# A change to a kernel

A Trainium2 kernel in Tile. Each change is traced through the code before it is run; then its result is given, and at the end why.

## The inputs

From the reference program:

~~~python
D_MODEL = 1024
BATCH = 1
SEQ = 512
DEPTH = 2
N_MIXERS = 4
EXPAND = 2
D_INNER = EXPAND * D_MODEL
EPS = 1e-6
SSD_HEAD_DIM = 64
SSD_HEADS = D_INNER // SSD_HEAD_DIM
SSD_GROUPS = 8
SSD_HPG = SSD_HEADS // SSD_GROUPS
SSD_STATE = 128
SSD_CONV = 5
SSD_CHUNK = 128
SSD_CONV_DIM = D_INNER + 2 * SSD_GROUPS * SSD_STATE
SSD_PROJ = D_INNER + SSD_CONV_DIM + 2 * SSD_HEADS
GLA_HEADS = 4
GLA_DK = D_MODEL // 2 // GLA_HEADS
GLA_DV = D_INNER // GLA_HEADS
GLA_RANK = 16
GLA_NORMALIZER = 16.0
GLA_CHUNK = 64
GLA_QK = GLA_HEADS * GLA_DK
GLA_PROJ = 2 * GLA_QK + 2 * D_INNER + 2 * GLA_RANK
HY_ORDER = 2
HY_SHORT = 3
HY_EMB = 33
HY_BANDS = (HY_EMB - 1) // 2
HY_FFN = 64
HY_INNER = 2
HY_FAST_PCT = 0.3
HY_SLOW_PCT = 1.5
HY_TARGET = 1e-2
HY_PROJ = (HY_ORDER + 2) * D_INNER
HY_FILT = 2 * HY_ORDER * D_INNER
ML_HEADS = 4
ML_DH = D_INNER // ML_HEADS
ML_DK = ML_DH // 2
ML_CONV = 5
ML_CHUNK = 64
ML_PROJ = 3 * D_INNER + 4 * ML_HEADS
~~~

The reference program's inputs, by name, type and shape:

~~~text
x: float32 [1, 512, 1024]
ssd_norm: float32 [1, 1024]
ssd_w_in: float32 [1, 1024, 6208]
ssd_conv_w: float32 [1, 5, 4096]
ssd_conv_b: float32 [1, 4096]
ssd_dt_bias: float32 [1, 2, 32]
ssd_a_log: float32 [1, 2, 32]
ssd_d: float32 [1, 32]
ssd_gnorm: float32 [1, 2048]
ssd_w_out: float32 [1, 2048, 1024]
gla_norm: float32 [1, 1024]
gla_w_in: float32 [1, 1024, 5152]
gla_w_gate: float32 [1, 2, 16, 512]
gla_b_gate: float32 [1, 2, 512]
gla_onorm: float32 [1, 512]
gla_w_out: float32 [1, 2048, 1024]
hy_norm: float32 [0, 1024]
hy_w_in: float32 [0, 1024, 8192]
hy_conv_w: float32 [0, 3, 6144]
hy_conv_b: float32 [0, 6144]
hy_ffn_w_in: float32 [0, 33, 64]
hy_ffn_b_in: float32 [0, 64]
hy_ffn_w_hid: float32 [0, 2, 64, 64]
hy_ffn_b_hid: float32 [0, 2, 64]
hy_ffn_freq: float32 [0, 3, 64]
hy_ffn_w_out: float32 [0, 64, 8192]
hy_d: float32 [0, 2, 2048]
hy_w_out: float32 [0, 2048, 1024]
ml_norm: float32 [0, 1024]
ml_w_in: float32 [0, 1024, 6160]
ml_conv_w: float32 [0, 5, 2048]
ml_conv_b: float32 [0, 2048]
ml_w_q: float32 [0, 4, 512, 256]
ml_w_k: float32 [0, 4, 512, 256]
ml_w_v: float32 [0, 4, 512, 512]
ml_gate_b: float32 [0, 2, 2, 4]
ml_skip: float32 [0, 4, 512]
ml_onorm: float32 [0, 512]
ml_w_out: float32 [0, 2048, 1024]
final_norm: float32 [1024]
~~~

## The kernel

This version passes the check below.

~~~python
from contextlib import ExitStack
import numpy as np
import concourse.bacc as bacc
import concourse.bass as bass
import concourse.tile as tile
from concourse import bass_utils, mybir
from concourse.masks import make_identity
F32 = mybir.dt.float32
F32R = mybir.dt.float32r
U8 = mybir.dt.uint8
AF = mybir.ActivationFunctionType
ALU = mybir.AluOpType
P = 128
L = 512
NT = 4
D = 1024
KD = 8
DI = 2048
EPS = 1e-6
G = 8
X0 = 2048
B0 = 4096
C0 = 5120
DT0 = 6144
GH = 4
GQ0 = 0
GK0 = 512
GV0 = 1024
GZ0 = 3072
GL0 = 5120
RAW_BUFS = 3
SPL_BUFS = 3
LOOK_RAW = 2
LOOK_SPL = 2
class Weights:
    def __init__(self, nc, pool):
        self.nc, self.pool = nc, pool
        self.specs = []
        self.raw = {}
        self.spl = {}
        self.pos = 0
        self.n_raw = 0
        self.n_spl = 0
    def add(self, src, shape, scale=None, pad=None):
        self.specs.append((src, shape, scale, pad))
    def _load(self, i):
        src, (a, b), scale, pad = self.specs[i]
        raw = self.pool.tile([P, 1024], F32, tag="wraw", name=f"wraw{i}", bufs=RAW_BUFS)
        v = raw[:, : a * b].rearrange("p (a b) -> p a b", a=a)
        if pad is None:
            self.nc.sync.dma_start(v, src)
        else:
            self.nc.gpsimd.memset(raw[:, : a * b], 0.0)
            for dst0, s in zip(pad, src):
                self.nc.sync.dma_start(v[:, :, dst0 : dst0 + s.shape[-1]], s)
        self.raw[i] = v
    def _split(self, i):
        nc = self.nc
        _, (a, b), scale, _ = self.specs[i]
        raw = self.raw.pop(i)
        hi = self.pool.tile([P, 1024], F32R, tag="whi", name=f"whi{i}", bufs=SPL_BUFS)
        lo = self.pool.tile([P, 1024], F32R, tag="wlo", name=f"wlo{i}", bufs=SPL_BUFS)
        vh = hi[:, : a * b].rearrange("p (a b) -> p a b", a=a)
        vl = lo[:, : a * b].rearrange("p (a b) -> p a b", a=a)
        if scale is None:
            nc.scalar.copy(vh, raw)
            nc.vector.tensor_tensor(out=vl, in0=raw, in1=vh.bitcast(F32), op=ALU.subtract)
        else:
            for j in range(a):
                g = scale[:, j : j + 1]
                nc.scalar.mul(vh[:, j], raw[:, j], g)
                nc.vector.scalar_tensor_tensor(
                    out=vl[:, j], in0=raw[:, j], scalar=g, in1=vh[:, j].bitcast(F32), op0=ALU.mult, op1=ALU.subtract
                )
        self.spl[i] = (vh, vl)
    def load_ahead(self):
        while self.n_raw < len(self.specs) and self.n_raw <= self.pos + LOOK_RAW:
            self._load(self.n_raw)
            self.n_raw += 1
    def next(self):
        n = len(self.specs)
        while self.n_spl < n and self.n_spl <= self.pos + LOOK_SPL:
            while self.n_raw <= self.n_spl:
                self._load(self.n_raw)
                self.n_raw += 1
            self._split(self.n_spl)
            self.n_spl += 1
        self.load_ahead()
        i = self.pos
        self.pos += 1
        return self.spl.pop(i)
def build(tc, I, out, dbg=None):
    nc = tc.nc
    ctx = ExitStack()
    dbg = dbg or {}
    def dump(name, ap):
        if name in dbg:
            nc.sync.dma_start(dbg[name], ap)
    with ctx:
        cp = ctx.enter_context(tc.tile_pool(name="cp", bufs=1))
        dr = ctx.enter_context(tc.tile_pool(name="dr", bufs=1, space=bass.MemoryType.DRAM))
        ps = ctx.enter_context(tc.tile_pool(name="ps", bufs=1, space=bass.MemoryType.PSUM))
        W = Weights(nc, cp)
        setup = ExitStack()
        ip = setup.enter_context(tc.tile_pool(name="ip", bufs=1))
        def mmb(name):
            return ps.tile([P, 512], F32, tag="mm", name=name, bufs=4)
        def wkb(name):
            return ps.tile([P, 512], F32, tag="wk", name=name, bufs=3)
        def cbb(name):
            return ps.tile([P, 512], F32, tag="cb", name=name, bufs=1)
        def mm3(pt, a, b, first, last):
            nc.tensor.matmul(pt, lhsT=a[0], rhs=b[0], start=first, stop=False)
            nc.tensor.matmul(pt, lhsT=a[0], rhs=b[1], start=False, stop=False)
            nc.tensor.matmul(pt, lhsT=a[1], rhs=b[0], start=False, stop=last)
        def split(hi, lo, src):
            nc.scalar.copy(hi, src)
            nc.vector.tensor_tensor(out=lo, in0=src, in1=hi.bitcast(F32), op=ALU.subtract)
        w_in1, w_out1 = I["ssd_w_in"][0], I["ssd_w_out"][0]
        w_in2, w_out2 = I["gla_w_in"][0], I["gla_w_out"][0]
        h = [cp.tile([P, D], F32, name=f"h{t}") for t in range(NT)]
        nrow = ip.tile([1, D], F32, name="nrow")
        nc.scalar.dma_start(nrow, I["ssd_norm"])
        for t in range(NT):
            nc.sync.dma_start(h[t], I["x"][0, t * P : (t + 1) * P, :])
        nbc2 = cp.tile([P, D], F32, name="nbc2")
        dsk = cp.tile([P, 32], F32, name="dsk")
        stA = ip.tile([P, P], F32, name="stA")
        stB = ip.tile([94, P], F32, name="stB")
        nc.gpsimd.memset(stB, 0.0)
        def small_loads():
            cw = I["ssd_conv_w"][0].rearrange("j (a b) -> j a b", b=P)
            nc.sync.dma_start(stB[92:93, 0:64], I["ssd_dt_bias"].rearrange("o d h -> o (d h)"))
            nc.sync.dma_start(stB[93:94, 0:64], I["ssd_a_log"].rearrange("o d h -> o (d h)"))
            nc.sync.dma_start(stB[0:32], cw[4])
            nc.sync.dma_start(stB[32:64], I["ssd_conv_b"][0].rearrange("(a b) -> a b", b=P))
            nc.sync.dma_start(stB[64:80], I["ssd_gnorm"][0].rearrange("(a b) -> a b", b=P))
            nc.sync.dma_start(stB[80:84], I["gla_onorm"][0].rearrange("(a b) -> a b", b=P))
            nc.sync.dma_start(stB[84:92], I["gla_b_gate"][0].rearrange("d (a b) -> (d a) b", b=P))
            nc.sync.dma_start(stA, cw[0:4].rearrange("j a b -> (j a) b"))
        idn = cp.tile([P, P], F32, name="idn")
        make_identity(nc, idn)
        one = cp.tile([P, P], F32, name="one")
        nc.vector.memset(one, 1.0)
        nhalf = cp.tile([P, 1], F32, name="nhalf")
        nc.vector.memset(nhalf, -0.5)
        ge = cp.tile([P, P], F32, name="ge")
        nc.gpsimd.affine_select(
            out=ge, in_=one, pattern=[[1, P]], compare_op=ALU.is_ge, fill=0.0, base=0, channel_multiplier=-1
        )
        rmf = cp.tile([P, L], F32, name="rmf")
        nc.vector.memset(rmf, 1.0)
        rmb = cp.tile([P, L], F32, name="rmb")
        nc.vector.memset(rmb, 1.0)
        nc.vector.memset(rmf.rearrange("p (c l) -> p c l", l=P)[:, :, 0:1], 0.0)
        nc.vector.memset(rmb.rearrange("p (c l) -> p c l", l=P)[:, :, P - 1 : P], 0.0)
        colA = cp.tile([P, P], F32, name="colA")
        colB = cp.tile([P, 94], F32, name="colB")
        def columns():
            pt = wkb("ptc")
            nc.tensor.transpose(pt[:, 0:94], stB, idn[0:94, 0:94])
            nc.tensor.transpose(pt[:, P : 2 * P], stA, idn)
            nc.scalar.mul(colB[:, 0:64], pt[:, 0:64], 0.5)
            nc.scalar.copy(colB[:, 64:94], pt[:, 64:94])
            nc.scalar.mul(colA, pt[:, P : 2 * P], 0.5)
        gnT, onT, bgT = colB[:, 64:80], colB[:, 80:84], colB[:, 84:92]
        dtbias, alog = colB[0:64, 92:93], colB[0:64, 93:94]
        def cwt(j, a):
            return colA[:, j * 32 + a : j * 32 + a + 1] if j < 4 else colB[:, a : a + 1]
        def cbias(a):
            return colB[:, 32 + a : 33 + a]
        def chan(w, c0, n=P):
            W.add(w[:, c0 : c0 + n].rearrange("(k p) f -> p k f", p=P), (KD, n))
        def tokm(w, c0):
            for kk in range(4):
                W.add(w[kk * 256 : (kk + 1) * 256, c0 : c0 + 512].rearrange("(k p) f -> p k f", p=P), (2, 512))
        def outw(w, r0, scale):
            for hf in range(2):
                for kk in range(2):
                    W.add(
                        w[r0 + kk * 256 : r0 + (kk + 1) * 256, hf * 512 : (hf + 1) * 512].rearrange(
                            "(k p) f -> p k f", p=P
                        ),
                        (2, 512),
                        scale=scale[:, kk * 2 : kk * 2 + 2],
                    )
        for g in range(G):
            if g % 2 == 0:
                tokm(w_in1, (g // 2) * 512)
            if g == 0:
                chan(w_in1, DT0, 64)
            chan(w_in1, B0 + g * P)
            chan(w_in1, C0 + g * P)
            chan(w_in1, X0 + g * 256)
            chan(w_in1, X0 + g * 256 + P)
            if g in (3, 5):
                outw(w_out1, (g // 2 - 1) * 512, gnT[:, 2 * (g - 3) : 2 * (g - 3) + 4])
        outw(w_out1, 2 * 512, gnT[:, 8:12])
        outw(w_out1, 3 * 512, gnT[:, 12:16])
        tokm(w_in2, GV0)
        W.add(
            [w_in2[:, GL0 + 16 * d : GL0 + 16 * (d + 1)].rearrange("(k p) f -> p k f", p=P) for d in range(2)],
            (KD, 64),
            pad=(0, 32),
        )
        for hd in range(GH):
            chan(w_in2, GQ0 + hd * P)
            chan(w_in2, GK0 + hd * P)
            if hd:
                outw(w_out2, (hd - 1) * 512, onT)
            tokm(w_in2, GZ0 + hd * 512)
            if hd + 1 < GH:
                tokm(w_in2, GV0 + (hd + 1) * 512)
        outw(w_out2, 3 * 512, onT)
        uh = cp.tile([P, KD, L], F32R, name="uh")
        ul = cp.tile([P, KD, L], F32R, name="ul")
        def rms(dst, ss, mul, add):
            nc.gpsimd.tensor_scalar(out=dst, in0=ss, scalar1=mul, scalar2=add, op0=ALU.mult, op1=ALU.add)
            nc.gpsimd.tensor_tensor(out=dst, in0=dst, in1=nhalf, op=ALU.pow)
        def norm_T(t, nb, xn):
            sa, sb, sc, rs = (cp.tile([P, 1], F32, tag=f"n{i}", name=f"n{i}", bufs=2) for i in range(4))
            hv = [h[t][:, i * 512 : (i + 1) * 512] for i in range(2)]
            xv = [xn[:, i * 512 : (i + 1) * 512] for i in range(2)]
            nc.scalar.activation(xv[0], hv[0], AF.Square, accum_out=sa)
            nc.gpsimd.tensor_scalar(out=sc, in0=sa, scalar1=1.0 / D, scalar2=EPS, op0=ALU.mult, op1=ALU.add)
            nc.scalar.activation(xv[1], hv[1], AF.Square, accum_out=sb)
            nc.gpsimd.tensor_scalar(out=rs, in0=sb, scalar1=1.0 / D, scalar2=sc, op0=ALU.mult, op1=ALU.add)
            nc.gpsimd.tensor_tensor(out=rs, in0=rs, in1=nhalf, op=ALU.pow)
            for hf in range(2):
                nc.vector.scalar_tensor_tensor(
                    out=xv[hf], in0=hv[hf], scalar=rs, in1=nb[hf], op0=ALU.mult, op1=ALU.mult
                )
                pt = wkb("ptn")
                for k in range(4):
                    nc.tensor.transpose(pt[:, k * P : (k + 1) * P], xv[hf][:, k * P : (k + 1) * P], idn)
                v = pt.rearrange("p (k l) -> p k l", k=4)
                sl = (slice(None), slice(hf * 4, hf * 4 + 4), slice(t * P, (t + 1) * P))
                split(uh[sl], ul[sl], v)
        def proj_ch(m=P):
            wh, wl = W.next()
            pt = mmb("pch")
            for k in range(KD):
                mm3(pt[0:m], (wh[:, k], wl[:, k]), (uh[:, k], ul[:, k]), k == 0, k == KD - 1)
            return pt
        def proj_tok(step=lambda: None):
            pts = [mmb(f"ptk{t}") for t in range(NT)]
            for kk in range(4):
                if kk:
                    step()
                wh, wl = W.next()
                for t in range(NT):
                    sl = slice(t * P, (t + 1) * P)
                    for j in range(2):
                        k = 2 * kk + j
                        mm3(pts[t], (uh[:, k, sl], ul[:, k, sl]), (wh[:, j], wl[:, j]), k == 0, k == KD - 1)
            return pts
        def proj_out(yts, step=lambda: None, done=lambda t, hf: None):
            for hf in range(2):
                pts = [mmb(f"po{t}") for t in range(NT)]
                for kk in range(2):
                    if hf or kk:
                        step()
                    wh, wl = W.next()
                    for t in range(NT):
                        for j in range(2):
                            k = 2 * kk + j
                            mm3(pts[t], yts(k, t), (wh[:, j], wl[:, j]), k == 0, k == 3)
                for t in range(NT):
                    hs = h[t][:, hf * 512 : (hf + 1) * 512]
                    nc.vector.tensor_tensor(out=hs, in0=hs, in1=pts[t], op=ALU.add)
                    done(t, hf)
        nbp = [mmb(f"nb{i}") for i in range(2)]
        for i in range(2):
            nc.tensor.matmul(
                nbp[i], lhsT=one[0:1], rhs=nrow[:, i * 512 : (i + 1) * 512], start=True, stop=True
            )
        W.load_ahead()
        for t in range(NT):
            norm_T(t, [b for b in nbp], ip.tile([P, D], F32, tag="xn", name=f"xn{t}", bufs=2))
        small_loads()
        nc.gpsimd.dma_start(dsk, I["ssd_d"][0].partition_broadcast(P))
        nc.gpsimd.dma_start(nbc2, I["gla_norm"][0].partition_broadcast(P))
        columns()
        dump("uh", uh.bitcast(F32))
        setup.close()
        with tc.tile_pool(name="sp", bufs=1, reuse_waits="tile") as sp:
            TM = {}
            def dt_part():
                pt = proj_ch(64)[0:64]
                def tl(n):
                    return sp.tile([64, L], F32, tag=n, name="d" + n, bufs=4 if n == "xw" else 2)
                v, e, s, q, r = (tl(n) for n in ("th", "et", "wt", "t2", "xw"))
                nc.scalar.activation(v, pt, AF.Identity, bias=dtbias)
                nc.scalar.activation(e, v, AF.Abs)
                nc.scalar.activation(e, e, AF.Exp, scale=-1.0)
                nc.vector.tensor_scalar(out=s, in0=e, scalar1=2.0, scalar2=None, op0=ALU.add)
                nc.vector.reciprocal(s, s)
                nc.vector.tensor_tensor(out=s, in0=s, in1=e, op=ALU.mult)
                nc.vector.tensor_tensor(out=q, in0=s, in1=s, op=ALU.mult)
                nc.vector.tensor_scalar(
                    out=r, in0=q, scalar1=2.0 / 13, scalar2=2.0 / 11, op0=ALU.mult, op1=ALU.add
                )
                nc.vector.tensor_tensor(out=r, in0=r, in1=q, op=ALU.mult)
                for c in (9, 7, 5, 3):
                    nc.vector.scalar_tensor_tensor(
                        out=r, in0=r, scalar=2.0 / c, in1=q, op0=ALU.add, op1=ALU.mult
                    )
                nc.vector.scalar_tensor_tensor(out=r, in0=r, scalar=2.0, in1=s, op0=ALU.add, op1=ALU.mult)
                nc.vector.scalar_tensor_tensor(out=v, in0=v, scalar=0.0, in1=r, op0=ALU.max, op1=ALU.add)
                ea = sp.tile([64, 1], F32, name="ea")
                nc.scalar.activation(ea, alog, AF.Exp)
                la = e
                nc.vector.tensor_scalar(out=la, in0=v, scalar1=ea, scalar2=-1.0, op0=ALU.mult, op1=ALU.mult)
                cum = q
                nc.vector.tensor_tensor_scan(
                    out=cum[0:32], data0=rmf[0:32], data1=la[0:32], initial=0.0, op0=ALU.mult, op1=ALU.add
                )
                nc.vector.tensor_tensor_scan(
                    out=cum[32:64, ::-1], data0=rmb[32:64, ::-1], data1=la[32:64, ::-1], initial=0.0,
                    op0=ALU.mult, op1=ALU.add,
                )
                cumd = dr.tile([G, 4, 8, P], F32, name="cumd")
                for cc in range(4):
                    for d in range(2):
                        nc.gpsimd.dma_start(
                            cumd[:, cc, 4 * d : 4 * d + 4], cum[32 * d : 32 * d + 32, cc * P : (cc + 1) * P]
                        )
                TM["cumd"] = cumd
                pt = wkb("ptd")
                pv = pt.rearrange("p (c k r) -> p c k r", c=4, k=2)
                for c in range(4):
                    nc.tensor.transpose(pv[:, c, 0], v[:, c * P : (c + 1) * P], idn[0:64, 0:64])
                    nc.tensor.transpose(pv[:, c, 1], cum[:, c * P : (c + 1) * P], idn[0:64, 0:64])
                dc = sp.tile([P, 4, 2, 64], F32, name="dc")
                nc.scalar.copy(dc, pv)
                dump("dt", v)
                dump("cum", cum)
                tot = sp.tile([64, 4], F32, name="tot")
                nc.vector.tensor_copy(tot[0:32], cum[0:32].rearrange("p (c l) -> p c l", l=P)[:, :, P - 1])
                nc.vector.tensor_copy(tot[32:64], cum[32:64].rearrange("p (c l) -> p c l", l=P)[:, :, 0])
                rr = sp.tile([64, 4, 64], F32, tag="y", name="rr", bufs=3)
                nc.vector.tensor_tensor(
                    out=rr,
                    in0=idn[0:64, 0:64].unsqueeze(1).to_broadcast([64, 4, 64]),
                    in1=tot.unsqueeze(2).to_broadcast([64, 4, 64]),
                    op=ALU.mult,
                )
                pt = wkb("ptt")
                nc.tensor.matmul(pt[:, 0:256], lhsT=one[0:64], rhs=rr.rearrange("p a b -> p (a b)"), start=True, stop=True)
                totb = sp.tile([P, 4, 64], F32, tag="y", name="totb", bufs=3)
                nc.scalar.copy(totb, pt[:, 0:256].rearrange("p (a b) -> p a b", a=4))
                dt, cu = dc[:, :, 0], dc[:, :, 1]
                diff = sp.tile([P, 4, 32], F32, name="diff")
                nc.vector.tensor_tensor(out=diff, in0=cu[:, :, 32:64], in1=cu[:, :, 0:32], op=ALU.subtract)
                ncb = sp.tile([P, 4, 32], F32, name="ncb")
                nc.vector.tensor_scalar(out=ncb, in0=cu[:, :, 32:64], scalar1=-1.0, scalar2=None, op0=ALU.mult)
                dlt = sp.tile([P, 4, 32], F32, name="dlt")
                nc.vector.tensor_tensor(out=dlt, in0=dt[:, :, 0:32], in1=dt[:, :, 32:64], op=ALU.subtract)
                ex = sp.tile([P, 4, 64], F32, name="ex")
                nc.scalar.activation(ex, cu, AF.Exp)
                ww = sp.tile([P, 4, 64], F32, name="ww")
                nc.vector.tensor_tensor(out=ww, in0=totb, in1=cu, op=ALU.subtract)
                nc.scalar.activation(ww, ww, AF.Exp)
                nc.vector.tensor_tensor(out=ww, in0=ww, in1=dt, op=ALU.mult)
                dec = sp.tile([P, 3, 2, 32], F32, name="dec")
                for j in (1, 2):
                    nc.scalar.activation(dec[:, j, 0], totb[:, j, 0:32], AF.Exp)
                    nc.scalar.activation(dec[:, j, 1], totb[:, 3 - j, 32:64], AF.Exp)
                TM.update(dt=dt, diff=diff, ncb=ncb, dlt=dlt, ex=ex, ww=ww, dec=dec)
            def conv_silu(pt, a, tag):
                cv = sp.tile([P, L], F32, tag=tag, name=f"cv{a}", bufs=2)
                th = sp.tile([P, L], F32, tag="th", name=f"th{a}", bufs=2)
                nc.scalar.activation(cv, pt, AF.Identity, bias=cbias(a), scale=cwt(2, a))
                for j in (1, 3, 0, 4):
                    s = j - 2
                    o0, o1 = max(0, -s), L - max(0, s)
                    nc.vector.scalar_tensor_tensor(
                        out=cv[:, o0:o1], in0=pt[:, o0 + s : o1 + s], scalar=cwt(j, a), in1=cv[:, o0:o1],
                        op0=ALU.mult, op1=ALU.add,
                    )
                nc.scalar.activation(th, cv, AF.Tanh)
                nc.vector.scalar_tensor_tensor(out=cv, in0=th, scalar=1.0, in1=cv, op0=ALU.add, op1=ALU.mult)
                return cv
            def proj_group(g, step):
                b = conv_silu(proj_ch(), 16 + g, "bch")
                step()
                c = conv_silu(proj_ch(), 24 + g, "cch")
                step()
                x0 = conv_silu(proj_ch(), 2 * g, "xch")
                step()
                x1 = conv_silu(proj_ch(), 2 * g + 1, "xch")
                dump(f"b{g}", b)
                dump(f"x{g}", x0)
                return b, c, x0, x1
            def z_gate(pts, pool, n):
                zs = []
                for t in range(NT):
                    z = pool.tile([P, 512], F32, tag="zs", name=f"zs{t}", bufs=n)
                    nc.scalar.activation(z, pts[t], AF.Tanh, scale=0.5)
                    nc.vector.scalar_tensor_tensor(
                        out=z, in0=z, scalar=1.0, in1=pts[t], op0=ALU.add, op1=ALU.mult
                    )
                    zs.append(z)
                return zs
            yT = {}
            def scan_group(g, bcx, zs):
                b, c, x0, x1 = bcx
                hs = slice(4 * g, 4 * g + 4)
                ex, ww, dec = TM["ex"], TM["ww"], TM["dec"]
                csl = [slice(cc * P, (cc + 1) * P) for cc in range(4)]
                def flat(t, d):
                    return t[:, d].rearrange("p a b -> p (a b)")
                bcs = {}
                def load_bc(cc):
                    bct = sp.tile([P, 2, 4, P], F32, tag="bct", name="bct", bufs=2)
                    nc.gpsimd.dma_start(
                        bct.rearrange("p d r l -> p (d r l)"),
                        TM["cumd"][g, cc].rearrange("a l -> (a l)").partition_broadcast(P),
                    )
                    bcs[cc] = bct
                load_bc(0)
                load_bc(1)
                xt = sp.tile([P, 4, 256], F32, tag="xt", name=f"xt{g}", bufs=2)
                for half in range(2):
                    pt = wkb("ptx")
                    for q in range(2):
                        for f, xx in enumerate((x0, x1)):
                            cc = half * 2 + q
                            nc.tensor.transpose(pt[:, q * 256 + f * P : q * 256 + (f + 1) * P], xx[:, csl[cc]], idn)
                    nc.scalar.copy(xt[:, 2 * half : 2 * half + 2], pt.rearrange("p (a b) -> p a b", a=2))
                bt = sp.tile([P, 4, P], F32, tag="bt", name=f"bt{g}", bufs=2)
                pt = wkb("ptb")
                for cc in range(4):
                    nc.tensor.transpose(pt[:, csl[cc]], b[:, csl[cc]], idn)
                nc.scalar.copy(bt, pt.rearrange("p (a b) -> p a b", a=4))
                cb = cbb("cb")
                for cc in range(4):
                    nc.tensor.matmul(cb[:, csl[cc]], lhsT=b[:, csl[cc]], rhs=c[:, csl[cc]], start=True, stop=True)
                yield
                dg = sp.tile([P, 4], F32, tag="dg", name="dg", bufs=2)
                jk = sp.tile([P, P], F32, tag="jk", name="jk", bufs=2)
                for cc in range(4):
                    nc.vector.scalar_tensor_tensor(
                        out=jk, in0=cb[:, csl[cc]], scalar=1.0, in1=idn, op0=ALU.mult, op1=ALU.mult,
                        accum_out=dg[:, cc : cc + 1],
                    )
                coef = sp.tile([P, 4, 4], F32, tag="coef", name="coef", bufs=2)
                nc.vector.tensor_tensor(
                    out=coef, in0=TM["dt"][:, :, 32 + 4 * g : 36 + 4 * g],
                    in1=dg.unsqueeze(2).to_broadcast([P, 4, 4]), op=ALU.mult,
                )
                nc.vector.tensor_tensor(
                    out=coef, in0=coef, in1=dsk[:, hs].unsqueeze(1).to_broadcast([P, 4, 4]), op=ALU.add
                )
                yh = sp.tile([P, 2, L], F32R, tag="yh", name=f"yh{g}", bufs=3)
                yl = sp.tile([P, 2, L], F32R, tag="yl", name=f"yl{g}", bufs=3)
                yT[g] = (yh, yl)
                ms, ys, S, xw = {}, {}, [], {}
                def wx(cc):
                    t = sp.tile([P, 2, 4, 64], F32, tag="xw", name=f"xw{cc}", bufs=4)
                    lo, hi = (0 if cc < 3 else 1), (2 if cc > 0 else 1)
                    wv = ww[:, cc].rearrange("p (d r) -> p d r", d=2)[:, lo:hi, hs]
                    n = hi - lo
                    nc.vector.tensor_tensor(
                        out=t[:, lo:hi],
                        in0=xt[:, cc].rearrange("p (r q) -> p r q", r=4).unsqueeze(1).to_broadcast([P, n, 4, 64]),
                        in1=wv.unsqueeze(3).to_broadcast([P, n, 4, 64]),
                        op=ALU.mult,
                    )
                    xw[cc] = t
                def states():
                    for j in range(3):
                        if j < 2:
                            wx(j)
                            wx(3 - j)
                        pt = wkb("pts")
                        nc.tensor.matmul(pt[:, 0:256], lhsT=bt[:, j], rhs=flat(xw[j], 0), start=True, stop=True)
                        nc.tensor.matmul(
                            pt[:, 256:512], lhsT=bt[:, 3 - j], rhs=flat(xw[3 - j], 1), start=True, stop=True
                        )
                        s = sp.tile([P, 2, 4, 64], F32, tag="st", name=f"st{j}", bufs=4)
                        pv = pt.rearrange("p (d r q) -> p d r q", d=2, r=4)
                        if j == 0:
                            nc.scalar.copy(s, pv)
                        else:
                            nc.vector.tensor_tensor(
                                out=s, in0=S[-1], in1=dec[:, j, :, hs].unsqueeze(3).to_broadcast([P, 2, 4, 64]),
                                op=ALU.mult,
                            )
                            nc.vector.tensor_tensor(out=s, in0=s, in1=pv, op=ALU.add)
                        S.append(s)
                def weights(cc):
                    bct = bcs.pop(cc)
                    et = sp.tile([P, 4, P], F32, tag="et", name="et", bufs=2)
                    wt = sp.tile([P, 4, P], F32, tag="wt", name="wt", bufs=2)
                    for r in range(4):
                        hh = 4 * g + r
                        nc.vector.scalar_tensor_tensor(
                            out=et[:, r], in0=bct[:, 0, r], scalar=TM["diff"][:, cc, hh : hh + 1], in1=bct[:, 1, r],
                            op0=ALU.add, op1=ALU.min,
                        )
                        nc.scalar.activation(et[:, r], et[:, r], AF.Exp, bias=TM["ncb"][:, cc, hh : hh + 1])
                        nc.scalar.activation(
                            wt[:, r], ge, AF.Identity, scale=TM["dlt"][:, cc, hh : hh + 1],
                            bias=TM["dt"][:, cc, 32 + hh : 33 + hh],
                        )
                    nc.vector.tensor_tensor(out=et, in0=et, in1=wt, op=ALU.mult)
                    nc.vector.tensor_tensor(
                        out=et, in0=et, in1=cb[:, csl[cc]].unsqueeze(1).to_broadcast([P, 4, P]), op=ALU.mult
                    )
                    ms[cc] = et
                    if cc < 2:
                        load_bc(cc + 2)
                def outputs(cc):
                    sl, et = csl[cc], ms.pop(cc)
                    pi = wkb("pti")
                    lo, hi = (0 if cc > 0 else 1), (2 if cc < 3 else 1)
                    if lo == 0:
                        nc.tensor.matmul(pi[:, 0:256], lhsT=c[:, sl], rhs=flat(S[cc - 1], 0), start=True, stop=True)
                    if hi == 2:
                        nc.tensor.matmul(pi[:, 256:512], lhsT=c[:, sl], rhs=flat(S[2 - cc], 1), start=True, stop=True)
                    n = hi - lo
                    t2 = sp.tile([P, 2, 4, 64], F32, tag="t2", name="t2", bufs=2)
                    ev = ex[:, cc].rearrange("p (d r) -> p d r", d=2)[:, lo:hi, hs]
                    nc.vector.tensor_tensor(
                        out=t2[:, lo:hi],
                        in0=pi.rearrange("p (d r q) -> p d r q", d=2, r=4)[:, lo:hi],
                        in1=ev.unsqueeze(3).to_broadcast([P, n, 4, 64]),
                        op=ALU.mult,
                    )
                    xc = sp.tile([P, 256], F32, tag="xc", name="xc", bufs=2)
                    for r in range(4):
                        q = slice(r * 64, (r + 1) * 64)
                        nc.scalar.mul(xc[:, q], xt[:, cc, q], coef[:, cc, r : r + 1])
                    py = wkb("pyi")
                    for r in range(4):
                        nc.tensor.matmul(
                            py[:, r * 64 : (r + 1) * 64], lhsT=et[:, r], rhs=xt[:, cc, r * 64 : (r + 1) * 64],
                            start=True, stop=True,
                        )
                    y = sp.tile([P, 256], F32, tag="y", name="y", bufs=3)
                    for i, d in enumerate(range(lo, hi)):
                        nc.vector.tensor_tensor(out=y, in0=xc if i == 0 else y, in1=flat(t2, d), op=ALU.add)
                    nc.vector.tensor_tensor(out=y, in0=y, in1=py[:, 0:256], op=ALU.add)
                    gz = zs[cc][:, (g % 2) * 256 : (g % 2 + 1) * 256]
                    nc.vector.tensor_tensor(out=y, in0=y, in1=gz, op=ALU.mult)
                    ss = sp.tile([P, 1], F32, tag="ss", name="ss", bufs=3)
                    rs = sp.tile([P, 1], F32, tag="rs", name="rs", bufs=3)
                    nc.scalar.activation(xc, y, AF.Square, scale=1.0 / 16, accum_out=ss)
                    rms(rs, ss, 1.0, 4 * EPS)
                    nc.scalar.mul(y, y, rs)
                    ys[cc] = y
                def transposed(half):
                    pt = wkb("pty")
                    for q in range(2):
                        y = ys.pop(2 * half + q)
                        for f in range(2):
                            nc.tensor.transpose(
                                pt[:, (f * 2 + q) * P : (f * 2 + q + 1) * P], y[:, f * P : (f + 1) * P], idn
                            )
                    ls = slice(half * 256, (half + 1) * 256)
                    split(yh[:, :, ls], yl[:, :, ls], pt.rearrange("p (f l) -> p f l", f=2))
                weights(0)
                yield
                states()
                yield
                weights(1)
                yield
                outputs(0)
                yield
                weights(2)
                yield
                outputs(1)
                yield
                weights(3)
                yield
                transposed(0)
                outputs(2)
                yield
                outputs(3)
                yield
                transposed(1)
            def yts1(pr):
                def f(k, t):
                    yh, yl = yT[2 * pr + k // 2]
                    sl = slice(t * P, (t + 1) * P)
                    return yh[:, k % 2, sl], yl[:, k % 2, sl]
                return f
            zs = {}
            grp = {}
            for g in range(G + 1):
                it = iter(scan_group(g - 1, grp.pop(g - 1), zs[(g - 1) // 2])) if g else iter(())
                left = [10, 4 * ((g % 2 == 0 and g < G) + (g < G) + (g in (3, 5, 8)))]
                def step():
                    n = -(-left[0] // max(left[1], 1))
                    left[0] -= n
                    left[1] -= 1
                    for _ in range(n):
                        next(it, None)
                if g < G:
                    if g % 2 == 0:
                        zs[g // 2] = z_gate(proj_tok(step), sp, 6)
                        step()
                    if g == 0:
                        dt_part()
                    grp[g] = proj_group(g, step)
                    step()
                if g in (3, 5, 8):
                    proj_out(yts1(g // 2 - 1 if g < 8 else 2), step)
                for _ in it:
                    pass
            proj_out(yts1(3))
        for t in range(NT):
            dump(f"h1_{t}", h[t])
        with tc.tile_pool(name="gp", bufs=1, reuse_waits="tile") as gp:
            nb2 = gp.tile([P, 4, D], F32, tag="big", name="nb2")
            n2 = [nbc2[:, i * 512 : (i + 1) * 512] for i in range(2)]
            wg = gp.tile([64, 512], F32, tag="gy", name="wg", bufs=2)
            for d in range(2):
                nc.gpsimd.dma_start(wg[32 * d : 32 * d + 16], I["gla_w_gate"][0, d])
            mk3 = gp.tile([P, P], F32, name="mk3")
            nc.vector.tensor_tensor(out=mk3, in0=one, in1=idn, op=ALU.add)
            lef = gp.tile([P, P], F32, tag="xx0", name="lef")
            nc.vector.tensor_tensor(out=lef, in0=mk3, in1=ge, op=ALU.subtract)
            mle = gp.tile([P, P], U8, name="mle")
            nc.vector.tensor_scalar(out=mle, in0=lef, scalar1=0.5, scalar2=None, op0=ALU.is_gt)
            for t in range(NT):
                norm_T(t, n2, nb2[:, t])
            def v_part(pts):
                vs = []
                for t in range(NT):
                    vh = gp.tile([P, 512], F32R, tag="vh", name="vh", bufs=5)
                    vl = gp.tile([P, 512], F32R, tag="vl", name="vl", bufs=5)
                    split(vh, vl, pts[t])
                    vs.append((vh, vl))
                return vs
            lgc = gp.tile([P, 8, L], F32, tag="big", name="lgc")
            def gates():
                pt = proj_ch(64)
                gl = gp.tile([64, L], F32, tag="bds", name="gl")
                nc.scalar.copy(gl, pt[0:64])
                ab = []
                for i in range(8):
                    d, hd = i // 4, i % 4
                    pt = wkb("ptg")
                    nc.tensor.matmul(
                        pt, lhsT=wg[32 * d : 32 * d + 16, hd * P : (hd + 1) * P], rhs=gl[32 * d : 32 * d + 16],
                        start=True, stop=True,
                    )
                    a = gp.tile([P, L], F32, tag=f"sc{i}", name=f"ab{i}")
                    nc.scalar.activation(a, pt, AF.Abs, bias=bgT[:, i : i + 1])
                    nc.vector.tensor_scalar(
                        out=lgc[:, i], in0=pt, scalar1=bgT[:, i : i + 1], scalar2=0.0, op0=ALU.add, op1=ALU.min
                    )
                    nc.scalar.activation(a, a, AF.Exp, scale=-1.0)
                    ab.append(a)
                for i in range(8):
                    nc.scalar.activation(ab[i], ab[i], AF.Ln, bias=1.0)
                for i in range(8):
                    a = ab[i]
                    nc.vector.tensor_tensor(out=a, in0=lgc[:, i], in1=a, op=ALU.subtract)
                    if i < 4:
                        nc.vector.tensor_tensor_scan(
                            out=lgc[:, i], data0=rmf, data1=a, initial=0.0, op0=ALU.mult, op1=ALU.add
                        )
                    else:
                        nc.vector.tensor_tensor_scan(
                            out=lgc[:, i, ::-1], data0=rmb[:, ::-1], data1=a[:, ::-1], initial=0.0,
                            op0=ALU.mult, op1=ALU.add,
                        )
            def b4(t):
                return t.rearrange("p (c l) -> p c l", l=P)
            def qk_part(hd):
                q = gp.tile([P, L], F32, tag="q", name=f"q{hd}", bufs=1)
                k = gp.tile([P, L], F32, tag="k", name=f"k{hd}", bufs=1)
                nc.scalar.mul(q, proj_ch(), float(P) ** -0.5)
                nc.scalar.copy(k, proj_ch())
                return q, k
            def att_part(hd, q, k):
                res = []
                q4, k4 = b4(q), b4(k)
                for d in range(2):
                    cu = b4(lgc[:, d * 4 + hd])
                    im, it = ((63, P - 1), (64, 0))[d]
                    qb, kb = (slice(1, 4), slice(0, 3)) if d == 0 else (slice(0, 3), slice(1, 4))
                    cm = gp.tile([P, 4, P], F32, tag="cm", name="cm", bufs=1)
                    ee = gp.tile([P, 4, P], F32, tag="ee", name="ee", bufs=2)
                    sc = [gp.tile([P, 4, P], F32, tag=f"sc{d * 4 + i}", name=f"sc{d * 4 + i}") for i in range(4)]
                    xx = gp.tile([P, 2, P], F32, tag=f"xx{d}", name="xx")
                    qm, km, qt, kt = sc
                    s16 = 1.0 / 16
                    eT = gp.tile([P, 4], F32, tag=f"eT{d}", name="eT", bufs=2)
                    nc.scalar.activation(eT, cu[:, :, it], AF.Exp, scale=s16)
                    nc.vector.tensor_tensor(
                        out=cm, in0=cu, in1=cu[:, :, im : im + 1].to_broadcast([P, 4, P]), op=ALU.subtract
                    )
                    nc.scalar.activation(ee, cm, AF.Exp, scale=s16)
                    nc.vector.tensor_tensor(out=qm, in0=ee, in1=q4, op=ALU.mult)
                    nc.scalar.activation(ee, cm, AF.Exp, scale=-s16)
                    nc.vector.tensor_tensor(out=km, in0=ee, in1=k4, op=ALU.mult)
                    e3 = gp.tile([P, 4, P], F32, tag="ee", name="e3", bufs=2)
                    nc.scalar.activation(e3[:, qb], cu[:, qb], AF.Exp, scale=s16)
                    if d == 0:
                        nc.vector.tensor_tensor(out=qt[:, 0:2], in0=e3[:, 1:3], in1=q4[:, 1:3], op=ALU.mult)
                        nc.vector.tensor_tensor(out=qt[:, 3], in0=e3[:, 3], in1=q4[:, 3], op=ALU.mult)
                        nc.scalar.mul(qt[:, 2], qt[:, 3], eT[:, 2:3])
                        nc.scalar.mul(xx, qt[:, 1:3], eT[:, 1:2])
                    else:
                        nc.vector.tensor_tensor(out=qt[:, 0], in0=e3[:, 0], in1=q4[:, 0], op=ALU.mult)
                        nc.vector.tensor_tensor(out=qt[:, 2:4], in0=e3[:, 1:3], in1=q4[:, 1:3], op=ALU.mult)
                        nc.scalar.mul(qt[:, 1], qt[:, 0], eT[:, 1:2])
                        nc.scalar.mul(xx, qt[:, 1:3], eT[:, 2:3])
                    nc.vector.tensor_tensor(
                        out=cm[:, kb], in0=cu[:, kb, it : it + 1].to_broadcast([P, 3, P]), in1=cu[:, kb], op=ALU.subtract
                    )
                    nc.scalar.activation(cm[:, kb], cm[:, kb], AF.Exp, scale=s16)
                    nc.vector.tensor_tensor(out=kt[:, kb], in0=cm[:, kb], in1=k4[:, kb], op=ALU.mult)
                    res.append((qm, km, qt, kt, xx))
                (qmf, kmf, qtf, ktf, xf), (qmb, kmb, qtb, ktb, xb) = res
                def fl(t):
                    return t.rearrange("p a b -> p (a b)")
                bd = cbb("bd")
                for J in range(4):
                    nc.tensor.matmul(bd[:, J * P : (J + 1) * P], lhsT=kmb[:, J], rhs=qmb[:, J], start=True, stop=True)
                bds = gp.tile([P, 4, P], F32, tag="bds", name="bds")
                nc.vector.tensor_tensor(
                    out=bds, in0=b4(bd), in1=mk3.unsqueeze(1).to_broadcast([P, 4, P]), op=ALU.mult
                )
                att = []
                for J in range(4):
                    pt = wkb("pta")
                    nc.tensor.matmul(pt[:, J * P : (J + 1) * P], lhsT=kmf[:, J], rhs=qmf[:, J], start=True, stop=True)
                    mm = lambda a, bb, l, r: nc.tensor.matmul(
                        pt[:, a * P : bb * P], lhsT=l, rhs=r, start=True, stop=True
                    )
                    if J == 0:
                        mm(1, 2, ktf[:, 0], qtf[:, 0])
                        mm(2, 4, ktf[:, 0], fl(xf))
                    elif J == 1:
                        mm(0, 1, ktb[:, 1], qtb[:, 0])
                        mm(2, 4, ktf[:, 1], fl(qtf[:, 1:3]))
                    elif J == 2:
                        mm(0, 2, ktb[:, 2], fl(qtb[:, 1:3]))
                        mm(3, 4, ktf[:, 2], qtf[:, 3])
                    else:
                        mm(0, 2, ktb[:, 3], fl(xb))
                        mm(2, 3, ktb[:, 3], qtb[:, 3])
                    nc.vector.copy_predicated(out=pt[:, J * P : (J + 1) * P], mask=mle, data=bds[:, J])
                    ah = gp.tile([P, L], F32R, tag="ah", name="ah", bufs=4)
                    al = gp.tile([P, L], F32R, tag="al", name="al", bufs=4)
                    split(ah, al, pt)
                    att.append((ah, al))
                return att
            yg = {}
            def o_part(hd, att, vs, zs):
                yh = gp.tile([P, 4, L], F32R, tag="gyh", name=f"gyh{hd}")
                yl = gp.tile([P, 4, L], F32R, tag="gyl", name=f"gyl{hd}")
                yg[hd] = (yh, yl)
                ys = {}
                def trans(t):
                    y = ys.pop(t)
                    sl = slice(t * P, (t + 1) * P)
                    pt = wkb("ptyg")
                    for f in range(4):
                        nc.tensor.transpose(pt[:, f * P : (f + 1) * P], y[:, f * P : (f + 1) * P], idn)
                    split(yh[:, :, sl], yl[:, :, sl], b4(pt))
                for t in range(NT):
                    sl = slice(t * P, (t + 1) * P)
                    po = wkb("pto")
                    for J in range(4):
                        ah, al = att[J]
                        mm3(po, (ah[:, sl], al[:, sl]), vs[J], J == 0, J == 3)
                    y = gp.tile([P, 512], F32, tag="gy", name="gy", bufs=2)
                    ss = gp.tile([P, 1], F32, tag="ss", name="ss", bufs=3)
                    rs = gp.tile([P, 1], F32, tag="rs", name="rs", bufs=3)
                    nc.scalar.activation(y, po, AF.Square, accum_out=ss)
                    rms(rs, ss, 1.0 / 128, 4 * EPS)
                    nc.vector.scalar_tensor_tensor(out=y, in0=po, scalar=rs, in1=zs[t], op0=ALU.mult, op1=ALU.mult)
                    ys[t] = y
                    if t:
                        trans(t - 1)
                trans(NT - 1)
            def yts2(hd):
                def f(k, t):
                    yh, yl = yg[hd]
                    sl = slice(t * P, (t + 1) * P)
                    return yh[:, k, sl], yl[:, k, sl]
                return f
            vs = v_part(proj_tok())
            gates()
            for hd in range(GH):
                q, k = qk_part(hd)
                att = att_part(hd, q, k)
                if hd:
                    proj_out(yts2(hd - 1))
                zs = z_gate(proj_tok(), gp, 5)
                o_part(hd, att, vs, zs)
                if hd + 1 < GH:
                    vs = v_part(proj_tok())
            nb3 = gp.tile([P, 4, D], F32, tag="big", name="nb3")
            nc.gpsimd.dma_start(nb3[:, 0], I["final_norm"].partition_broadcast(P))
            part = {}
            def final(t, hf):
                hs = h[t][:, hf * 512 : (hf + 1) * 512]
                nb = nb3[:, 0, hf * 512 : (hf + 1) * 512]
                ss = gp.tile([P, 1], F32, tag="ss", name="ss", bufs=3)
                if hf == 0:
                    o = gp.tile([P, 512], F32, tag=f"sc{t}", name=f"o{t}")
                    se = gp.tile([P, 1], F32, tag=f"se{t}", name=f"se{t}")
                    nc.scalar.activation(o, hs, AF.Square, accum_out=ss)
                    nc.gpsimd.tensor_scalar(out=se, in0=ss, scalar1=1.0 / D, scalar2=EPS, op0=ALU.mult, op1=ALU.add)
                    nc.vector.tensor_tensor(out=o, in0=hs, in1=nb, op=ALU.mult)
                    part[t] = (o, se)
                    return
                o, se = part[t]
                o2 = gp.tile([P, 512], F32, tag=f"sc{4 + t}", name=f"o2{t}")
                rs = gp.tile([P, 1], F32, tag="rs", name="rs", bufs=3)
                nc.scalar.activation(o2, hs, AF.Square, accum_out=ss)
                nc.gpsimd.tensor_scalar(out=rs, in0=ss, scalar1=1.0 / D, scalar2=se, op0=ALU.mult, op1=ALU.add)
                nc.gpsimd.tensor_tensor(out=rs, in0=rs, in1=nhalf, op=ALU.pow)
                nc.vector.scalar_tensor_tensor(out=o2, in0=hs, scalar=rs, in1=nb, op0=ALU.mult, op1=ALU.mult)
                nc.sync.dma_start(out[0, t * P : (t + 1) * P, 512:1024], o2)
                nc.scalar.mul(o, o, rs)
                nc.scalar.dma_start(out[0, t * P : (t + 1) * P, 0:512], o)
            proj_out(yts2(GH - 1), done=final)
NAMES = (
    "x", "ssd_norm", "ssd_w_in", "ssd_conv_w", "ssd_conv_b", "ssd_dt_bias", "ssd_a_log", "ssd_d", "ssd_gnorm",
    "ssd_w_out", "gla_norm", "gla_w_in", "gla_w_gate", "gla_b_gate", "gla_onorm", "gla_w_out", "final_norm",
)
def kernel(**inputs):
    arrs = {n: np.ascontiguousarray(np.asarray(inputs[n])) for n in NAMES}
    nc = bacc.Bacc("TRN2", target_bir_lowering=False, num_devices=1)
    aps = {
        n: nc.dram_tensor(f"in_{n}_dram", a.shape, mybir.dt.from_np(a.dtype), kind="ExternalInput").ap()
        for n, a in arrs.items()
    }
    o = nc.dram_tensor("out_dram", (1, L, D), F32, kind="ExternalOutput").ap()
    with tile.TileContext(nc) as tc:
        build(tc, aps, o)
    res = bass_utils.run_bass_kernel_spmd(nc, [{f"in_{n}_dram": a for n, a in arrs.items()}], core_ids=[0])
    return np.asarray(res.results[0]["out_dram"])
~~~

## The check

Each version is built for the chip and then run in the instruction-level simulator with its race detector on. The run must end, and the outputs must be finite and agree with the reference within bounds. A version can fail by a data race, a semaphore race, a deadlock, NaN or inf, wrong values, a read of memory that it has not written, or a refusal by the build. The simulator fills memory that was never written with NaN and refuses most reads of bytes that still belong to an earlier tile. Tile gives a tile its slot at its first write; tiles of one tag take their slots in the order in which the code first writes them, while other ready work may be reordered; a deadlock over slots is found when the kernel is built. The race detector takes semaphore waits and drains, with what follows from them, as order. Queue order serves between TensorE's matmuls and transposes, except in the row-tile case below; on another engine it does not order a compute instruction's write after an earlier compute instruction's read, whatever the distance. It also counts as data races, when nothing orders them, two engines on one PSUM bank and 32-partition quadrant, reads included; two matmuls from different row tiles of one tiling mode into one bank and quadrant; and two Pool instructions in which different Q7 cores both read or both write the same 16 partitions, the cores being counted from each operand's start partition. A wait on an engine's compute instruction covers its earlier compute instructions. Most reads of SBUF or PSUM bytes last written under another tensor's name are refused, padding included.

## Change 1, to the kernel above

~~~diff
--- before.py
+++ after.py
@@ -148,6 +148,8 @@
         nc.gpsimd.affine_select(
             out=ge, in_=one, pattern=[[1, P]], compare_op=ALU.is_ge, fill=0.0, base=0, channel_multiplier=-1
         )
+        mlt = cp.tile([P, P], U8, name="mlt")
+        nc.vector.tensor_scalar(out=mlt, in0=ge, scalar1=0.5, scalar2=None, op0=ALU.is_lt)
         rmf = cp.tile([P, L], F32, name="rmf")
         nc.vector.memset(rmf, 1.0)
         rmb = cp.tile([P, L], F32, name="rmb")
@@ -288,8 +290,8 @@
             def dt_part():
                 pt = proj_ch(64)[0:64]
                 def tl(n):
-                    return sp.tile([64, L], F32, tag=n, name="d" + n, bufs=4 if n == "xw" else 2)
-                v, e, s, q, r = (tl(n) for n in ("th", "et", "wt", "t2", "xw"))
+                    return sp.tile([64, L], F32, tag=n, name="d" + n, bufs=4 if n in ("xw", "st") else 2)
+                v, e, s, q, r = (tl(n) for n in ("th", "st", "xch", "t2", "xw"))
                 nc.scalar.activation(v, pt, AF.Identity, bias=dtbias)
                 nc.scalar.activation(e, v, AF.Abs)
                 nc.scalar.activation(e, e, AF.Exp, scale=-1.0)
@@ -350,12 +352,10 @@
                 totb = sp.tile([P, 4, 64], F32, tag="y", name="totb", bufs=3)
                 nc.scalar.copy(totb, pt[:, 0:256].rearrange("p (a b) -> p a b", a=4))
                 dt, cu = dc[:, :, 0], dc[:, :, 1]
-                diff = sp.tile([P, 4, 32], F32, name="diff")
-                nc.vector.tensor_tensor(out=diff, in0=cu[:, :, 32:64], in1=cu[:, :, 0:32], op=ALU.subtract)
-                ncb = sp.tile([P, 4, 32], F32, name="ncb")
-                nc.vector.tensor_scalar(out=ncb, in0=cu[:, :, 32:64], scalar1=-1.0, scalar2=None, op0=ALU.mult)
-                dlt = sp.tile([P, 4, 32], F32, name="dlt")
-                nc.vector.tensor_tensor(out=dlt, in0=dt[:, :, 0:32], in1=dt[:, :, 32:64], op=ALU.subtract)
+                eb = sp.tile([P, 4, 64], F32, name="eb")
+                nc.vector.tensor_scalar(out=eb, in0=dt, scalar1=1e-38, scalar2=None, op0=ALU.max)
+                nc.scalar.activation(eb, eb, AF.Ln)
+                nc.vector.tensor_tensor(out=eb, in0=eb, in1=cu, op=ALU.subtract)
                 ex = sp.tile([P, 4, 64], F32, name="ex")
                 nc.scalar.activation(ex, cu, AF.Exp)
                 ww = sp.tile([P, 4, 64], F32, name="ww")
@@ -366,7 +366,7 @@
                 for j in (1, 2):
                     nc.scalar.activation(dec[:, j, 0], totb[:, j, 0:32], AF.Exp)
                     nc.scalar.activation(dec[:, j, 1], totb[:, 3 - j, 32:64], AF.Exp)
-                TM.update(dt=dt, diff=diff, ncb=ncb, dlt=dlt, ex=ex, ww=ww, dec=dec)
+                TM.update(dt=dt, eb=eb, ex=ex, ww=ww, dec=dec)
             def conv_silu(pt, a, tag):
                 cv = sp.tile([P, L], F32, tag=tag, name=f"cv{a}", bufs=2)
                 th = sp.tile([P, L], F32, tag="th", name=f"th{a}", bufs=2)
@@ -412,7 +412,7 @@
                     return t[:, d].rearrange("p a b -> p (a b)")
                 bcs = {}
                 def load_bc(cc):
-                    bct = sp.tile([P, 2, 4, P], F32, tag="bct", name="bct", bufs=2)
+                    bct = sp.tile([P, 2, 4, P], F32, tag="bct", name="bct", bufs=4)
                     nc.gpsimd.dma_start(
                         bct.rearrange("p d r l -> p (d r l)"),
                         TM["cumd"][g, cc].rearrange("a l -> (a l)").partition_broadcast(P),
@@ -491,20 +491,16 @@
                         S.append(s)
                 def weights(cc):
                     bct = bcs.pop(cc)
-                    et = sp.tile([P, 4, P], F32, tag="et", name="et", bufs=2)
-                    wt = sp.tile([P, 4, P], F32, tag="wt", name="wt", bufs=2)
-                    for r in range(4):
-                        hh = 4 * g + r
-                        nc.vector.scalar_tensor_tensor(
-                            out=et[:, r], in0=bct[:, 0, r], scalar=TM["diff"][:, cc, hh : hh + 1], in1=bct[:, 1, r],
-                            op0=ALU.add, op1=ALU.min,
-                        )
-                        nc.scalar.activation(et[:, r], et[:, r], AF.Exp, bias=TM["ncb"][:, cc, hh : hh + 1])
-                        nc.scalar.activation(
-                            wt[:, r], ge, AF.Identity, scale=TM["dlt"][:, cc, hh : hh + 1],
-                            bias=TM["dt"][:, cc, 32 + hh : 33 + hh],
-                        )
-                    nc.vector.tensor_tensor(out=et, in0=et, in1=wt, op=ALU.mult)
+                    for d in range(2):
+                        for r in range(4):
+                            i = d * 32 + 4 * g + r
+                            nc.scalar.activation(
+                                bct[:, d, r], bct[:, d, r], AF.Exp, bias=TM["eb"][:, cc, i : i + 1]
+                            )
+                    et = bct[:, 0]
+                    nc.vector.copy_predicated(
+                        out=et, mask=mlt.unsqueeze(1).to_broadcast([P, 4, P]), data=bct[:, 1]
+                    )
                     nc.vector.tensor_tensor(
                         out=et, in0=et, in1=cb[:, csl[cc]].unsqueeze(1).to_broadcast([P, 4, P]), op=ALU.mult
                     )
@@ -618,7 +614,7 @@
             wg = gp.tile([64, 512], F32, tag="gy", name="wg", bufs=2)
             for d in range(2):
                 nc.gpsimd.dma_start(wg[32 * d : 32 * d + 16], I["gla_w_gate"][0, d])
-            mk3 = gp.tile([P, P], F32, name="mk3")
+            mk3 = one
             nc.vector.tensor_tensor(out=mk3, in0=one, in1=idn, op=ALU.add)
             lef = gp.tile([P, P], F32, tag="xx0", name="lef")
             nc.vector.tensor_tensor(out=lef, in0=mk3, in1=ge, op=ALU.subtract)
~~~

### Trace

1. Hunks in order.
- a. New `mlt`, [128,128] U8 in `cp`, written by VectorE from `ge` with `is_lt` 0.5.
- b. In `dt_part`, `e` moves from tag "et" to "st" (bufs 4), and `s` from "wt" to "xch" (bufs 2).
- c. `diff`, `ncb`, `dlt` are replaced by `eb` [128,4,64] = Ln(max(dt,1e-38)) − cu.
- d. `TM` carries `eb`.
- e. Tag "bct" goes from 2 to 4 bufs.
- f. `weights`: eight in-place Exp on `bct[:, d, r]` with bias `eb`, `et = bct[:, 0]`, one `copy_predicated` with a broadcast mask. Tags "et" and "wt" vanish.
- g. `mk3` aliases `one`, which is overwritten in place with one + idn.

2. `mlt`. `affine_select` with `pattern=[[1, P]]`, `channel_multiplier=-1`, `is_ge` gives ge[p,l] = 1 where l − p ≥ 0. So `mlt` is 1 where l < p. A U8 output in SBUF from `tensor_scalar` on VectorE is a 1-byte write outside PSUM. The line writes all 128×128 bytes, after `ge`, before any read.

3. Tags in `dt_part`. Do the buf counts agree and the slots come free? "st" is declared `bufs=4` in `states`, and `tl` now gives 4. "xch" is `bufs=2` in `conv_silu`, and `tl` gives 2. `e` (alias `la`) is last read by the two scans. `s` is last read by the `scalar=2.0, in1=s` line. Both reads lie inside `dt_part`, which runs at g = 0 before `proj_group(0)` writes `x0`, `x1` and before any `states`. So `s` holds xch slot 0, `x0` takes slot 1, and `x1` waits only on `s`'s release, which depends on nothing later.

4. Space, per partition. "bct" is 2·4·128·4 = 4096 B a slot, so +8192. "et" and "wt" were 2048 B × 2 each, −8192. `diff`, `ncb`, `dlt` at 512 B each give −1536, and `eb` gives +1024. "st" slots were 2·4·64·4 = 2048 B and "xch" 2048 B, equal to `e` and `s`. `mlt` adds 128 B, and `gp` loses 512 B. The net is a small shrink in both phases.

5. "bct" slots. `et` now lives in `bct`, so bct(cc) is held until the `py` matmuls of `outputs(cc)`. Program order in one group: load 0, load 1, weights(0), load 2, weights(1), load 3, outputs(0), weights(2), outputs(1), weights(3), outputs(2), outputs(3). Four tiles are live at load 3, matching bufs = 4. `for _ in it: pass` drains the generator before the next group's `load_bc(0)`, so each new tile waits on readers earlier in the program. No cycle forms.

6. Meaning of the operands. `cumd[g, cc, 4d + r]` holds the cumulative sum for head 4g + r, direction d, broadcast to all partitions. So bct[p,d,r,l] = cum_d[l]. `eb[:, cc, i]` with i = d·32 + 4g + r is ln(dt_d[p]) − cum_d[p]. For g = 0, d = 0, i runs 0..3. For g = 3, d = 1, 44..47. For g = 7, d = 1, 60..63, inside 64. The activation yields dt_d[p]·exp(cum_d[l] − cum_d[p]).

7. Selected values. For l ≥ p, `et` keeps direction 0, and for l < p `copy_predicated` takes direction 1. The old code gave exp(min(cumf[l] − cumf[p], cumb[l] − cumb[p])) times dt_f where `ge` = 1 and dt_b elsewhere. `la = -dt·exp(alog)` is never positive. The forward sum falls with l, so cumf[l] − cumf[p] ≤ 0 for l ≥ p while the backward difference is ≥ 0 there. The min picked forward on that side and backward on the other. The kept entries agree with the old ones up to the Ln and Exp rounding.

8. Does the removed `op1=ALU.min` guard anything? It was the only clamp before the Exp. Now `nc.scalar.activation(bct[:, d, r], bct[:, d, r], AF.Exp, bias=...)` runs on the full 128×128 square for each direction. For d = 0, l = 0, p = 127 the argument is cumf[0] − cumf[127] + ln dt[127] = exp(alog)·(sum of dt over positions 1..127) + ln dt. For d = 1, l = 127, p = 0 the mirror holds. fp32 exp overflows above about 88.7.

9. Size of the argument. Overflow needs exp(alog) × mean dt above about 0.7 over one chunk. `setup_inputs` is not printed, so the drawn `ssd_a_log` and `ssd_dt_bias` are not known. The printed lines form dt as softplus of a projection of normalised rows plus a bias. With exp(alog) = 1 and mean dt 0.7 (softplus near 0) the sum is 127 × 0.7 ≈ 89, at the edge. With exp(alog) = 16, mean dt 0.045 is enough. There are 64 head-directions × 4 chunks = 256 sums, and one suffices. An overflow to +inf in the discarded triangle is likely.

10. Does the inf reach an output? bct[:, 0] can hold inf only where l < p, which is where `mlt` = 1. `copy_predicated` overwrites those entries with bct[:, 1], whose argument is ≤ ln dt there. bct[:, 1] can hold inf only where l > p, which the mask does not copy. A predicated copy selects and does not multiply, so no inf·0 arises. `et` is finite before the multiply by `cb`, and bct[:, 1] is not read again. The inf stays on the way: it is written by the activation and is present in both operands of the `copy_predicated`. The failure list counts inf on the way.

11. `eb` itself. 1e-38 is below the smallest normal fp32 (1.18e-38), but it matters only if dt is 0, which needs e = exp(−|v|) to underflow with v very negative. That is unlikely. `dc` is fully written by `nc.scalar.copy(dc, pv)` before `eb` reads it. Ln between Exps costs table loads only; the Trainium skill, "ScalarE: Activation LUTs", says the back end places a load before each activation that needs one.

12. Legality of `copy_predicated`. `out`, `data` and `mask` are in SBUF, all starting at partition 0, which meets the equal-start condition in the Trainium skill, "VectorE: DVE Perf Modes". The mask has a zero step in its middle dimension. The Trainium skill does not say whether this instruction accepts that, so a small chance of build refusal remains. `out` is bytes 0–2047 of the tile and `data` 2048–4095, disjoint.

13. Ordering in `weights`. DMA write, ScalarE in-place writes, VectorE update and TensorE read all name the one tile `bct`, so Tile's RAW/WAR tracking supplies each wait. The removed `et` and `wt` tiles take only their own waits away.

14. `mk3 = one`. The readers of `one` are `affine_select`, the `nbp` matmuls and the `ptt` matmul, all earlier in the program. After the overwrite only `lef` and `bds` read it, and both want one + idn.

15. Weighing. Slots, space, indices and the kept values close. The build meets the broadcast mask first, but nothing printed shows a refusal. The unclamped Exp of steps 8 and 9 overflows on any schedule if one chunk's decay exceeds about 88.7, first possible at g = 0, `weights(0)`. A pass needs either mild inputs or tolerance of an inf that is later overwritten. The forecast is inf on the way, in the Exp over `bct`.

Verdict before the run: it produces NaN or inf (chance of passing: 30 in 100).

### Result

The version produced NaN or inf.

~~~text
NonfiniteError: dt.float32@bct_1582_set+384:[[1024, 128], [1, 128]]_acted has 987 nonfinite elements, 6.024169921875%
~~~

## Trying a fix

Steps 8 to 10 found this: offset 384 is `bct[:, 0, 3]`, the forward direction with r = 3, where the unclamped Exp left 987 of 16384 elements nonfinite. A repair can bound the argument beforehand; capping `bct` at `cu[p]` leaves kept entries unchanged and serves both directions.

~~~diff
--- before.py
+++ after.py
@@ -367,5 +367,5 @@
                     nc.scalar.activation(dec[:, j, 0], totb[:, j, 0:32], AF.Exp)
                     nc.scalar.activation(dec[:, j, 1], totb[:, 3 - j, 32:64], AF.Exp)
-                TM.update(dt=dt, eb=eb, ex=ex, ww=ww, dec=dec)
+                TM.update(dt=dt, cu=cu, eb=eb, ex=ex, ww=ww, dec=dec)
             def conv_silu(pt, a, tag):
                 cv = sp.tile([P, L], F32, tag=tag, name=f"cv{a}", bufs=2)
@@ -492,4 +492,8 @@
                 def weights(cc):
                     bct = bcs.pop(cc)
+                    cv = TM["cu"][:, cc].rearrange("p (d r) -> p d r", d=2)[:, :, hs]
+                    nc.vector.tensor_tensor(
+                        out=bct, in0=bct, in1=cv.unsqueeze(3).to_broadcast([P, 2, 4, P]), op=ALU.min
+                    )
                     for d in range(2):
                         for r in range(4):
~~~

After the min, cum[l] is at most cum[p], so the Exp argument is at most about ln dt[p] and cannot overflow. Both scans are monotone, so the selected triangles keep their values. `cu` is a view of `dc`, which `TM["dt"]` already keeps live, so no space is added. The broadcast follows the pattern used for `ex`. What remains is a second fault hidden until now, in the masked copy or in the rounding of `eb`; a pass is likely. Chance of passing: 87 in 100.

The patched version passed the check.

The run confirms that capping `bct` at `cu[p]` removes the overflow; the patched version was not run on a chip. The patch cures the fault. It gives up a little of the change: one more VectorE `min` over `bct` per `weights` call, on which all eight Exps wait. A per-head `tensor_scalar` that adds `eb` and applies a constant upper bound, before an Exp without bias, would also serve.

## Why change 1 failed

The message shows that a nonfinite activation result stops the run, even where a later instruction would overwrite it. In the earlier kernel `op1=ALU.min`, followed by the bias `ncb`, held the argument at or below zero.

By the code, the overflowed entries are overwritten or unselected before the multiply by `cb`, so likely only the checker objects; not run on a chip.

The trace in hindsight. Steps 8 and 10 decided it: the one spotted the unclamped Exp, the other followed the inf to the activation's output and counted it as a failure although masked. Step 9 rested on the unprinted `setup_inputs` and a guess at `ssd_a_log` and dt; the message settles that the overflow occurs, on a forward slice. Its "mean dt 0.045 is enough" leaves out the ln dt term of step 8: 16 × 127 × 0.045 is about 91.4, and adding ln 0.045, about −3.1, gives 88.3, just short of 88.7 if dt[127] is at the mean. Step 12's doubt over the broadcast mask is settled for the build and simulator, since the patched version keeps that line and passed. It also keeps the `eb` floor of step 11, the tag moves of step 3, the slot count of step 5 and the alias of step 14. The message does not name the group or chunk.

To carry over. When a change removes a clamp before an Exp of cumulative-sum differences and masks afterwards, compute the largest argument in the discarded triangle as well. Where it can pass about 88.7 in fp32, put a bound or the selection before the Exp.
